# A change to a kernel

A Trainium2 kernel in raw Bass. Each change is traced through the code before it is run; then its result is given, and at the end why.

## The inputs

From the reference program:

~~~python
D_MODEL = 1024
BATCH = 1
SEQ = 256
DEPTH = 1
HEAD_DIM = 64
DA_HEADS = 4
DA_QK = DA_HEADS * 2 * HEAD_DIM
DA_V = DA_HEADS * 2 * HEAD_DIM
NA_HEADS = 8
NA_W = NA_HEADS * HEAD_DIM
GRID_W = 64
NA_ROWS = 8
NA_COLS = 16
Q_BLOCK = 128
D_FF = int(math.ceil(8 * D_MODEL / 3 / 256) * 256)
IN_COLS = 2 * DA_QK + DA_V + 3 * NA_W + 2 * D_MODEL
EPS = 1e-6
NEG = -1e30
MLA_HEADS = 8
MLA_NOPE_DIM = 64
MLA_ROPE_DIM = 32
MLA_QK_DIM = MLA_NOPE_DIM + MLA_ROPE_DIM
MLA_V_DIM = 64
MLA_WIDTH = MLA_HEADS * MLA_V_DIM
MLA_Q_RANK = 384
MLA_KV_RANK = 256
ROPE_THETA = 10000.0
GLA_HEADS = 4
GLA_DV = D_MODEL // 2
GLA_DK = GLA_DV // 2
GLA_HEAD_K = GLA_DK // GLA_HEADS
GLA_HEAD_V = GLA_DV // GLA_HEADS
GLA_GATE_RANK = 16
GLA_GATE_TAU = 16.0
GLA_CHUNK = 64
D_FF_2 = -(-8 * D_MODEL // (3 * 256)) * 256
NORM_EPS = 1e-6
IN_SIZES = (MLA_Q_RANK, MLA_KV_RANK, MLA_ROPE_DIM,
            GLA_DK, GLA_DK, GLA_DV, GLA_GATE_RANK, GLA_DV,
            D_MODEL, D_MODEL)
def setup_inputs(seed=0):
    out = dict(first_inputs(seed))
    for name, value in second_inputs(seed + 1).items():
        if name != "x":
            out[name + "_2"] = value
    return out
def setup_inputs(seed=0):
    import zlib
    import numpy as np
    out = dict(_drawn_inputs(seed))
    spreads = {}
    factors = {'subln_w': 3.056,
     'rpb': 2.714,
     'post_mix_w': 2.982,
     'pre_ffn_w': 3.124,
     'post_ffn_w': 4.538,
     'ln_mix_2': 6.456,
     'mla_norm_cq_2': 8.0,
     'mla_norm_ckv_2': 8.0,
     'gla_b_gate_2': 6.942,
     'gla_norm_2': 8.0,
     'ln_ffn_2': 16.566,
     'final_norm_2': 8.075}
    for name, (base, spread) in spreads.items():
        noise = np.random.default_rng([zlib.crc32(name.encode()), seed]).standard_normal(out[name].shape)
        drawn = base * np.exp(spread * noise) if base else spread * noise
        out[name] = __import__('jax').numpy.asarray(drawn.astype(out[name].dtype))
    for name, factor in factors.items():
        out[name] = (out[name] * factor).astype(out[name].dtype)
    return out
~~~

## The kernel

This version passes the check below. Parts that the changes do not touch are left out, as marked.

~~~python
import math
from contextlib import ExitStack
import concourse.bass as bass
from concourse import mybir
F32 = mybir.dt.float32
F32R = mybir.dt.float32r
I32 = mybir.dt.int32
U32 = mybir.dt.uint32
ALU = mybir.AluOpType
ACT = mybir.ActivationFunctionType
AX = mybir.AxisListType
P = 128
SEQ = 256
TOKS = SEQ // P
D = 1024
KD = D // P
D_FF = 2816
KF = D_FF // P
EPS = 1e-6
FAR = 1e30
BIG = 3e38
DA_HEADS, NA_HEADS, HD = 4, 8, 64
GRID, NA_ROWS, NA_COLS = 64, 8, 16
RPB_ROW, RPB_HEAD = 2 * NA_COLS - 1, (2 * NA_ROWS - 1) * (2 * NA_COLS - 1)
MLA_H, NOPE, ROPE, MLA_QK, MLA_V = 8, 64, 32, 96, 64
Q_RANK, KV_RANK = 384, 256
GLA_H, GLA_DK, GLA_DV, GLA_CHUNK = 4, 64, 128, 64
LEVELS = (32, 16, 8, 4, 2, 1)
RING = 8
RAW = 3
SUPER = [
# ... lines 32 to 57 left out
SC = {s[0]: s for s in SUPER}
FIRST, UNITS = {}, []
# ... lines 60 to 62 left out
def timeline(last=None):
    out = []
    def do(*step):
        return ("do",) + step
    def mm(name, group, tasks=(), lead=0, every=1):
        n = SC[name][2]
        items = [("mm", name, t, kt) for g in range(0, n, group) for t in range(TOKS)
                 for kt in range(g, min(g + group, n))]
        left = list(tasks)
        for i, it in enumerate(items):
            out.append(it)
            if left and i >= lead and (i - lead) % every == 0:
                out.extend(left.pop(0))
        for rest in left:
            out.extend(rest)
    def whole(name, t):
        out.extend(("mm", name, t, kt) for kt in range(SC[name][2]))
    def ffn(up, down, tag):
        out.append(do("norm_turn", tag, 0))
        whole(f"{up}0", 0)
        out.append(do("norm_turn", tag, 1))
        for kt in range(KD):
            out.append(("mm", f"{up}0", 1, kt))
            if kt == 4:
                out.append(do("ffn_turn", f"{up}0", 0))
        for j in range(1, 6):
            name = f"{up}{j}"
            mm(name, 4, [[do("ffn_turn", f"{up}{j - 1}", 1)], [do("ffn_turn", name, 0)]], 4, 11)
        tail = KF - 6
        for kt in range(tail):
            for t in range(TOKS):
                out.append(("mm", down, t, kt))
                if (t, kt) == (0, 2):
                    out.append(do("ffn_turn", f"{up}5", 1))
        for t in range(TOKS):
            out.extend(("mm", down, t, kt) for kt in range(tail, KF))
    out.append(do("norm_turn", "mix", 0))
    whole("qk_a", 0)
    out.append(do("norm_turn", "mix", 1))
    whole("qk_a", 1)
    mm("v_a_q_b", 2, [[do("qk_a_turn", 0)], [do("qk_a_turn", 1)]], 1, 4)
    q = [[] for _ in range(24)]
# ... lines 105 to 124 left out
    mm("gate_a", 1, q[8:16], 1, 2)
    mm("gate_b", 1, q[16:24], 1, 2)
    mm("branch_a", 4)
    mm("branch_b", 4)
    for t in range(TOKS):
        out.append(do("norm_turn", "merged", t))
        whole("out", t)
    ffn("up", "down", "ffn")
    if last == 1:
        return out
    for t in range(TOKS):
        out.append(do("norm_turn", "mix2", t))
        whole("latent", t)
    mm("gla_qkv", 4, [[do("latent_turn", 0)], [do("latent_turn", 1)]], 4, 4)
    mm("gla_og", 4, [[do("gla_qk_turn", 0)], [do("gla_qk_turn", 1)]], 4, 4)
    g = [[] for _ in range(13)]
# ... lines 141 to 163 left out
            m[i + 8].append(do("turn_y", "mla", i // 4))
    mm("gate_b2", 1, m[0:8], 1, 2)
    mm("gla_o", 1, m[8:16], 0, 1)
    mm("mla_o", 4)
    for t in range(TOKS):
        out.append(do("norm_turn", "merged2", t))
        whole("out2", t)
    ffn("up2", "down2", "ffn2")
    return out
def program(nc, known, last, ins, out):
    marks, counts, sems = {}, {}, {}
    steps = timeline(last)
    ctx = ExitStack()
    with ctx:
        def tick(name, key=None, by=1):
            if name not in sems:
                sems[name] = ctx.enter_context(nc.semaphore(name))
            counts[name] = counts.get(name, 0) + by
            marks[name, key] = counts[name]
            return sems[name], by
        def at(name, key=None):
            if name not in sems:
                sems[name] = ctx.enter_context(nc.semaphore(name))
            return sems[name], known.get((name, key), 1) if known else 1
        def last_of(name):
            return sems[name], counts[name]
        def sb(name, shape, dtype=F32, scope=ctx):
            return scope.enter_context(nc.sbuf_tensor(name, shape, dtype))
# ... lines 192 to 194 left out
        row = sb("row", [P, TOKS, D])
        hT = [sb("h_high", [P, KD, SEQ], F32R), sb("h_low", [P, KD, SEQ], F32R)]
# ... lines 197 to 211 left out
        after = sb("sum_after", [P, P])
        lmask = sb("level_mask", [P, 7, GLA_CHUNK])
        def sb1(name, shape, dtype=F32):
            return sb(name, shape, dtype, att1)
# ... lines 216 to 231 left out
        with ExitStack() as s:
# ... lines 233 to 240 left out
            ED = sb("level_decay", [P, 512], F32, s)
            QE = sb("level_q", [P, 2, SEQ], F32, s)
            gz, KE = QE, gl
            AC = sb("gla_attn_parts", [P, 2, 4, GLA_CHUNK], F32, s)
            AT = sb("gla_attn_T", [P, TOKS, 2, 2, 2, GLA_CHUNK], F32, s)
            dchunk = sb("chunk_decay", [P, 2, 4], F32, s)
            ST = sb("gla_states", [P, 3, 2, GLA_DV], F32, s)
# ... lines 248 to 272 left out
        acc = ctx.enter_context(nc.psum_tensor("acc", [P, 4, 512], F32))
        aux = [ctx.enter_context(nc.psum_tensor(f"aux{i}", [P, 512], F32)) for i in range(4)]
        def acc_of(t):
            return acc[:, 2 * t:2 * t + 2, :]
        free_col = [0]
        cols = {}
        def stat(key, n=1):
            if key not in cols:
                cols[key] = free_col[0]
                free_col[0] += n
                assert free_col[0] <= 256
            return stats[:, cols[key]:cols[key] + n]
        def operand(name, kt):
            if name in ("branch_a", "mla_o"):
                return yT, kt
            if name in ("branch_b", "gla_o"):
                return yT, 4 + kt
            if name == "uq":
                return yT, kt
            if name == "ukv":
                return yT, 3 + kt
            if name in ("down", "down2"):
                return (yT, kt) if kt < KD else (fT, kt - KD)
            return hT, kt
        OPERAND_READY = {"qk_a": "mix", "branch_a": "y_da", "branch_b": "y_na", "out": "merged", "up0": "ffn",
# ... lines 298 to 310 left out
        def slot_free(u):
            name, kt = UNITS[u]
            return ("mm_done", (name, TOKS - 1)) if kt == SC[name][2] - 1 else ("weights_used", u)
        def unit_width(name):
            return sum(p_[2] for p_ in SC[name][3])
        def att_q(kind, hb, i):
            qt, n = divmod(i, 4)
            s_ = slice(qt * P, qt * P + P)
            if kind == "mla":
                return qmT[:, 2 * n + hb, s_]
            return (qaT if kind == "da" else qbT)[:, hb, n, s_]
        def att_k(kind, hb, i):
            qt, n = divmod(i, 4)
            if kind == "mla":
                return kmT[:, 2 * n + hb, 0:(qt + 1) * P]
            return (kaT if kind == "da" else kbT)[:, n, :]
        def att_keys(kind, i):
            return (i // 4 + 1) * P if kind == "mla" else SEQ
# ... lines 329 to 332 left out
        def _(sp):
            dram = ins
            for t in range(TOKS):
                sp.dma_start(x[:, t, :], dram["x"][0, t * P:(t + 1) * P, :]).then_inc(*tick("x_loaded", t, 16))
            def bc(ap, n=P):
                return ap.to_broadcast([n, ap.shape[-1]]) if ap.shape[0] == 1 else ap
            def load_small(dst, src, key):
                sp.dma_start(dst, src).then_inc(*tick("small_loaded", key, 16))
            sp.dma_start(gain[:, 0, :], bc(dram["pre_mix_w"])).then_inc(*tick("gain0", "mix", 16))
            def weights(u):
                name, kt = UNITS[u]
                slot = u % RAW
                if u >= RAW:
                    sp.wait_ge(*at("low_ready", u - RAW))
                for m, c, w, d in SC[name][3]:
                    src = dram[SC[name][1][m]][0, kt * P:(kt + 1) * P, c:c + w]
                    sp.dma_start(raw[:, slot, d:d + w], src).then_inc(*tick(f"raw_loaded{slot}", u, 16))
# ... lines 350 to 398 left out
        def _(act):
            split = [0]
            def advance(n):
                while split[0] < min(n, n_units):
                    u = split[0]
                    w = unit_width(UNITS[u][0])
                    act.wait_ge(*at(f"raw_loaded{u % RAW}", u))
                    if u >= RING:
                        act.wait_ge(*at(*slot_free(u - RING)))
                    nc.scalar.activation(hi[:, u % RING, 0:w], raw[:, u % RAW, 0:w], ACT.Copy)\
                        .then_inc(*tick("high_ready", u))
                    split[0] += 1
            def turned_high(key, bank, n, dst, kt0, t):
                act.wait_ge(*at("turned", key))
                nc.scalar.activation(dst[0][:, kt0:kt0 + n, t * P:(t + 1) * P],
                                     aux[bank][:, 0:n * P].rearrange("p (k s) -> p k s", k=n), ACT.Copy)\
                    .then_inc(*tick("turned_high", key))
            def sum_squares(src, junk, key):
                nc.scalar.activation(junk, src, ACT.Square, accum_out=stat(("ss", key))).then_inc(
                    *tick("sumsq", key))
            def pre_norm(tag, t):
                sum_squares(x[:, t, :], row[:, t, :], (tag, t))
            def take(name, t):
                a0, a1 = acc[:, 2 * t, :], acc[:, 2 * t + 1, :]
                if name not in ("branch_a", "branch_b", "gla_o", "mla_o", "out2", "down2"):
                    act.wait_ge(*at("mm_done", (name, t)))
                if name == "qk_a":
                    nc.scalar.activation(row[:, t, :].rearrange("p (b c) -> p b c", b=2), acc_of(t), ACT.Copy)\
                        .then_inc(*tick("acc_act", (name, t)))
                elif name in ("v_a_q_b", "k_b_v_b"):
                    act.wait_ge(*at("turned", ("qk_a", t, 1) if name == "v_a_q_b" else ("q_b", t)))
                    nc.scalar.activation(row[:, t, 0:512], a1 if name == "v_a_q_b" else a0, ACT.Copy)\
                        .then_inc(*tick("acc_act", (name, t)))
                elif name in ("gate_a", "gate_b"):
                    g = gates1[:, int(name == "gate_b"), t, :]
                    act.wait_ge(*at("vec", ("gate_sum", name, t)))
                    nc.scalar.activation(g, g, ACT.Exp, scale=-1.0).then_inc(*tick("act", ("gate_exp", name, t)))
                elif name in ("gate_a2", "gate_b2"):
                    g = (ga2 if name == "gate_a2" else gb2)[:, t, :]
                    nc.scalar.activation(g.rearrange("p (b c) -> p b c", b=2), acc_of(t), ACT.Exp, scale=-1.0)\
                        .then_inc(*tick("acc_act", (name, t)))
                elif name in ("out", "down"):
                    sum_squares(acc_of(t), row[:, t, :].rearrange("p (b c) -> p b c", b=2), ("post_" + name, t))
                elif name.startswith("up"):
                    w = SC[name][3][0][2]
                    if name[-1] != "0":
                        act.wait_ge(*at("turned", (name[:-1] + str(int(name[-1]) - 1), t)))
                    nc.scalar.activation(fe[:, t, 0:w], a0[:, 0:w], ACT.Exp, scale=-1.0)\
                        .then_inc(*tick("act", ("ffn_exp", name, t)))
                elif name == "latent":
                    sum_squares(a0[:, 0:Q_RANK], row[:, t, 0:Q_RANK], ("cq", t))
                    sum_squares(a1[:, 0:KV_RANK], row[:, t, Q_RANK:Q_RANK + KV_RANK], ("ckv", t))
                elif name == "gla_qkv":
                    nc.scalar.activation(gqk[:, t, :], a0, ACT.Copy).then_inc(*tick("acc_act", (name, t)))
                elif name == "gla_og":
                    nc.scalar.activation(lr[:, t, :], a1[:, 0:16], ACT.Copy).then_inc(*tick("act", ("lr", t)))
                    nc.scalar.activation(sil[:, t, :], a0, ACT.Exp, scale=-1.0)\
                        .then_inc(*tick("act", ("og_exp", t)))
                elif name == "uq":
                    act.wait_ge(*at("turned", ("latent", t, 1)))
                    nc.scalar.activation(row[:, t, 0:768].rearrange("p (b c) -> p b c", b=2),
                                         acc_of(t)[:, :, 0:384], ACT.Copy, scale=-1.0)\
                        .then_inc(*tick("acc_act", (name, t)))
                elif name == "ukv":
                    nc.scalar.activation(
                        ktm[:, t, :, 0:NOPE].rearrange("p (b h) d -> p b h d", b=2),
                        acc_of(t).rearrange("p b (h d) -> p b h d", d=P)[:, :, :, 0:NOPE], ACT.Copy)\
                        .then_inc(*tick("acc_act", (name, t)))
                nxt = {"out": "ffn", "down": "mix2", "out2": "ffn2", "down2": "final"}.get(name)
                if nxt and not (last == 1 and name == "down"):
                    act.wait_ge(*at("residual", (name, t)))
                    pre_norm(nxt, t)
            GAIN0 = {"mix": ("ffn", "pre_ffn_w"), "ffn": ("mix2", "ln_mix_2"), "mix2": ("ffn2", "ln_ffn_2")}
            GAIN1 = {"ffn": ("down", "post_ffn_w"), "mix2": ("final", "final_norm_2")}
            def step(kind, *a):
                if kind == "norm_turn":
                    tag, t = a
                    for b in range(2):
                        turned_high((tag, t, b), 2 * t + b, 4, hT, 4 * b, t)
                    if t == TOKS - 1:
                        for n, table in enumerate((GAIN0, GAIN1)):
                            if tag in table:
# ... lines 481 to 506 left out
                elif kind == "score":
                    kind, i = a
                    n = att_keys(kind, i)
                    T = probs[kind]
# ... lines 511 to 594 left out
                        nc.scalar.activation(dst[:, 4 * (b % 2):4 * (b % 2) + 4, t * P:(t + 1) * P],
                                             aux[b][0:MLA_QK, :].rearrange("p (k s) -> p k s", k=4), ACT.Copy)\
                            .then_inc(*tick("turned_out", ("mla", t, b)))
            act.wait_ge(*at("vec", "sin_args"))
            nc.scalar.activation(sin[:, :, :], sin[:, :, :], ACT.Sin)
            for n in range(2):
                i = nc.scalar.activation(cos2[:, :, n, :], angle[:, :, :], ACT.Sin)
            i.then_inc(*tick("act", "rotary"))
            for t in range(TOKS):
                act.wait_ge(*at("x_loaded", t))
                pre_norm("mix", t)
            act.wait_ge(*at("vec", "lambda_dots"))
            nc.scalar.activation(lam[:, 0:2], lam[:, 0:2], ACT.Exp).then_inc(*tick("act", "lambda_exp"))
            for i, st in enumerate(steps):
                if st[0] == "mm":
# ... lines 610 to 615 left out
        def _(pe):
            reader = {}
            acc_reader = {}
            def operand_key(tag, t):
                if tag.startswith("y_"):
                    return ("y", tag[2:], t)
                return (tag, t, 1)
            def into(bank):
                if bank in reader:
                    pe.wait_ge(*at(*reader[bank]))
            def turn(key, bank, tiles, read):
                into(bank)
                for n, src in enumerate(tiles):
                    w = src.shape[-1]
                    i = nc.tensor.transpose(aux[bank][0:w, n * P:(n + 1) * P], src, ident[:, :])
                i.then_inc(*tick("turned", key))
                reader[bank] = read
            def slices(ap, n):
                return [ap[:, k * P:(k + 1) * P] for k in range(n)]
            ACC_READ = {"qk_a": ("acc_act",), "v_a_q_b": ("acc_act", "acc_vec"), "k_b_v_b": ("acc_act", "acc_vec"),
# ... lines 636 to 665 left out
            def step(kind, *a):
# ... lines 667 to 700 left out
                elif kind == "turn_p":
                    kind, i = a
                    T = probs[kind]
# ... lines 704 to 849 left out
        def _(dve):
            split = [0]
            def advance(n):
                while split[0] < min(n, n_units):
                    u = split[0]
                    w = unit_width(UNITS[u][0])
                    dve.wait_ge(*at("high_ready", u))
                    nc.vector.tensor_tensor(lo[:, u % RING, 0:w], raw[:, u % RAW, 0:w],
                                            hi[:, u % RING, 0:w].bitcast(F32), ALU.subtract)\
                        .then_inc(*tick("low_ready", u))
                    split[0] += 1
            def then(i):
                i.then_inc(*tick("vec_chain"))
                dve.wait_ge(*last_of("vec_chain"))
            def signal(i, name, key, wait=False):
                i.then_inc(*tick(name, key))
                if wait:
                    dve.wait_ge(*last_of(name))
            def turned_low(key, bank, n, dst, kt0, t):
                dve.wait_ge(*at("turned_high", key))
                s = slice(t * P, (t + 1) * P)
                nc.vector.tensor_tensor(dst[1][:, kt0:kt0 + n, s],
                                        aux[bank][:, 0:n * P].rearrange("p (k s) -> p k s", k=n),
                                        dst[0][:, kt0:kt0 + n, s].bitcast(F32), ALU.subtract)\
                    .then_inc(*tick("turned_low", key))
            def normed(tag, t, g):
                dve.wait_ge(*at("rstd", (tag, t)))
                dve.wait_ge(*at(f"gain{g}", tag))
                nc.vector.scalar_tensor_tensor(row[:, t, :], x[:, t, :], stat(("rstd", (tag, t))), gain[:, g, :],
                                               ALU.mult, ALU.mult).then_inc(*tick("normed", (tag, t)))
            late = []
            def reciprocals():
                while late:
                    g, key = late.pop(0)
                    dve.wait_ge(*at("pool", ("gate_sum1", *key)))
                    signal(nc.vector.reciprocal(g, g), "vec", ("gate", *key))
            def bcast(ap, n):
                return ap.rearrange("p (k o) -> p k o", o=1).to_broadcast([P, ap.shape[1], n])
            def take(name, t):
                a0, a1 = acc[:, 2 * t, :], acc[:, 2 * t + 1, :]
                reciprocals()
                dve.wait_ge(*at("mm_done", (name, t)))
                two = lambda ap: ap.rearrange("p (b c) -> p b c", b=2)
                if name == "v_a_q_b":
                    signal(nc.vector.tensor_copy(va[:, t, :], a0), "acc_vec", (name, t))
                elif name == "k_b_v_b":
                    signal(nc.vector.tensor_copy(vb[:, t, :], a1), "acc_vec", (name, t))
                elif name == "gla_qkv":
                    signal(nc.vector.tensor_copy(gv[:, t, :], a1), "acc_vec", (name, t))
                elif name in ("gate_a", "gate_b"):
                    g = gates1[:, int(name == "gate_b"), t, :]
                    dve.wait_ge(*at("gate_bias"))
                    i = nc.vector.tensor_tensor(two(g), acc_of(t), two(g), ALU.add)
                    i.then_inc(*tick("vec", ("gate_sum", name, t)))
                    late.append((g, (name, t)))
                elif name in ("gate_a2", "gate_b2"):
                    late.append(((ga2 if name == "gate_a2" else gb2)[:, t, :], (name, t)))
                elif name in ("branch_a", "gla_o"):
                    g = gates1[:, 0, t, :] if name == "branch_a" else gb2[:, t, :]
                    dve.wait_ge(*at("vec", ("gate", {"branch_a": "gate_a", "gla_o": "gate_b2"}[name], t)))
                    signal(nc.vector.tensor_tensor(two(row[:, t, :]), acc_of(t), two(g), ALU.mult),
                           "acc_vec", (name, t))
                elif name in ("branch_b", "mla_o"):
                    g = gates1[:, 1, t, :] if name == "branch_b" else ga2[:, t, :]
                    dve.wait_ge(*at("vec", ("gate", {"branch_b": "gate_b", "mla_o": "gate_a2"}[name], t)))
                    signal(nc.vector.tensor_tensor(two(g), acc_of(t), two(g), ALU.mult), "acc_vec", (name, t), True)
                    signal(nc.vector.tensor_tensor(row[:, t, :], row[:, t, :], g, ALU.add),
                           "merged", ("merged" if name == "branch_b" else "merged2", t))
                elif name in ("out", "down"):
# ... lines 919 to 930 left out
                elif name.startswith("up"):
                    w = SC[name][3][0][2]
                    e = fe[:, t, 0:w]
                    dve.wait_ge(*at("act", ("ffn_exp", name, t)))
                    then(nc.vector.tensor_scalar(e, e, 1.0, None, ALU.add))
                    then(nc.vector.reciprocal(e, e))
                    then(nc.vector.tensor_tensor(e, a0[:, 0:w], e, ALU.mult))
                    signal(nc.vector.tensor_tensor(e, a1[:, 0:w], e, ALU.mult), "acc_vec", (name, t))
                elif name == "latent":
                    dve.wait_ge(*at("small2_loaded"))
                    for key, g, s, src in (("cq", cq_w, slice(0, Q_RANK), a0[:, 0:Q_RANK]),
# ... lines 942 to 953 left out
                    then(nc.vector.tensor_tensor(kr[:, t, 1, :], r[:, 0, 1, :], r[:, 1, 1, :], ALU.add))
                elif name == "gla_og":
                    s = sil[:, t, :]
                    dve.wait_ge(*at("act", ("og_exp", t)))
                    then(nc.vector.tensor_scalar(s, s, 1.0, None, ALU.add))
                    then(nc.vector.reciprocal(s, s))
                    signal(nc.vector.tensor_tensor(s, a0, s, ALU.mult), "acc_vec", (name, t))
                elif name == "uq":
                    dve.wait_ge(*at("acc_act", (name, t)))
                    q = row[:, t, 0:768].rearrange("p (h d) -> p h d", h=MLA_H)[:, :, NOPE:MLA_QK]
                    c = cos2[:, t, :, :].rearrange("p a b -> p (a b)").rearrange("p (o d) -> p o d", o=1)\
                        .to_broadcast([P, MLA_H, ROPE])
                    s = sin[:, t, :].rearrange("p (o d) -> p o d", o=1).to_broadcast([P, MLA_H, 16])
                    A = rt[:, 0, :, :, :].rearrange("p h a d -> p h (a d)")
                    B = rt[:, 1, :, :, :].rearrange("p h a d -> p h (a d)")
# ... lines 969 to 981 left out
                    signal(nc.vector.tensor_copy(ktm[:, t, :, NOPE:MLA_QK], k), "vec", ("k_rotated", t))
# ... lines 983 to 985 left out
            def step(kind, *a):
                if kind == "norm_turn":
                    tag, t = a
                    for b in range(2):
                        turned_low((tag, t, b), 2 * t + b, 4, hT, 4 * b, t)
                elif kind == "qk_a_turn":
                    t, = a
                    dve.wait_ge(*at("turned", ("qk_a", t, 0)))
                    for c in range(2):
                        s = slice(c * HD, c * HD + HD)
# ... lines 996 to 1000 left out
                elif kind == "score":
                    kind, i = a
                    qt, n = divmod(i, 4)
                    T = probs[kind]
# ... lines 1005 to 1026 left out
                elif kind == "combine":
                    i, = a
                    T = T1[:, i % 2, :]
# ... lines 1030 to 1133 left out
                    signal(nc.vector.tensor_tensor(o, aux[t].rearrange("p (h d) -> p h d", h=4),
                                                   bcast(stat(("rstd", ("gla", t)), 4), P), ALU.mult),
                           "vec", ("gla_heads", t))
            for i in range(16):
                m = nc.vector.memset(inv[:, i:i + 1], 1.0 / (10000.0 ** (i / 16)))
            for n in range(4):
                m = nc.vector.memset(stat("q_scale", 4)[:, n:n + 1], -HD ** -0.5 * 4.0 ** (n + 1))
# ... lines 1141 to 1162 left out
                                                   op1=ALU.add, accum_out=lam[:, n:n + 1])
                signal(m, "vec", "lambda_dots")
            nc.vector.tensor_scalar(sub_w[:, :], sub_w[:, :], 0.8, None, ALU.mult)
            for t in range(TOKS):
                normed("mix", t, 0)
            dve.wait_ge(*at("pool", "iota"))
            nc.vector.scalar_tensor_tensor(dist[:, :, :], dist[:, :, :], -1.0, dist[:, :, :], ALU.mult, ALU.max)
            dve.wait_ge(*at("act", "lambda_exp"))
            then(nc.vector.tensor_tensor(lam[:, 2:3], lam[:, 0:1], lam[:, 1:2], ALU.subtract))
            signal(nc.vector.tensor_scalar(lam[:, 2:3], lam[:, 2:3], 0.8 - 0.6, None, ALU.add), "vec", "lambda", True)
# ... lines 1173 to 1176 left out
                        take(*finish[i])
                else:
                    step(*st[1:])
            reciprocals()
        @block.gpsimd
        def _(pool):
            g = nc.gpsimd
            def then(i):
                i.then_inc(*tick("pool_chain"))
                pool.wait_ge(*last_of("pool_chain"))
            def done(i, name, key):
                i.then_inc(*tick(name, key))
                pool.wait_ge(*last_of(name))
            def rstd(sem, key, n, width=1):
                pool.wait_ge(*at(sem, key))
                ms = stat(("ms", key), width)
                then(g.tensor_scalar(ms, stat(("ss", key), width), 1.0 / n, EPS, ALU.mult, ALU.add))
                done(g.tensor_tensor(stat(("rstd", key), width), ms, half[:, 0:width], ALU.pow), "rstd", key)
            def take(name, t):
                if name in ("gate_a", "gate_b"):
                    gt = gates1[:, int(name == "gate_b"), t, :]
                    pool.wait_ge(*at("act", ("gate_exp", name, t)))
                    done(g.tensor_scalar(gt, gt, 1.0, 1.0, ALU.mult, ALU.add), "pool", ("gate_sum1", name, t))
                elif name in ("gate_a2", "gate_b2"):
                    gt = (ga2 if name == "gate_a2" else gb2)[:, t, :]
                    pool.wait_ge(*at("acc_act", (name, t)))
                    done(g.tensor_scalar(gt, gt, 1.0, 1.0, ALU.mult, ALU.add), "pool", ("gate_sum1", name, t))
                elif name in ("out", "down"):
                    rstd("sumsq", ("post_" + name, t), D)
                elif name == "latent":
                    rstd("sumsq", ("cq", t), Q_RANK)
                    rstd("sumsq", ("ckv", t), KV_RANK)
                elif name == "gla_og":
                    pool.wait_ge(*at("acc_vec", (name, t)))
                    s = sil[:, t, :].rearrange("p (h d) -> p h d", h=4)
                    done(g.tensor_tensor(s, s, gln_w.rearrange("p (o d) -> p o d", o=1).to_broadcast([P, 4, GLA_DV]),
                                    ALU.mult), "pool", ("silu", t))
                nxt = {"out": "ffn", "down": "mix2", "out2": "ffn2", "down2": "final"}.get(name)
                if nxt and not (last == 1 and name == "down"):
                    rstd("sumsq", (nxt, t), D)
            def step(kind, *a):
                if kind == "da_norm":
                    rstd("sumsq_vec", ("da", a[0]), GLA_DV, 4)
                elif kind == "decay_logits":
                    pool.wait_ge(*at("act", "exp_abs_z"))
                    done(g.tensor_scalar(gz[:, :, :], gz[:, :, :], 1.0, 1.0, ALU.mult, ALU.add), "pool", "one_plus")
                elif kind == "decay_sums":
                    pool.wait_ge(*at("act", "qdec_exp"))
                    for hb in range(2):
                        s = slice(hb * 64, hb * 64 + 64)
                        done(g.tensor_tensor(qdec[s, hb, :, :], qdec[s, hb, :, :], gqT[s, :, :], ALU.mult), "pool", "qdec")
                    pool.wait_ge(*at("act", "kdec_exp"))
                    done(g.tensor_tensor(kdec[:, :, :], kdec[:, :, :], gqk[:, :, 256:512], ALU.mult), "pool", "kdec")
                elif kind == "gla_decay":
                    n, = a
                    pool.wait_ge(*at("act", ("level_exp", n)))
                    if n:
                        pool.wait_ge(*at("gla_done", ("level", n)))
                    e = ED.rearrange("p (f s) -> p f s", f=2)
                    done(g.tensor_tensor(QE[:, :, :], gqT[:, :, :], e, ALU.mult), "pool", ("level_qk", n))
                    done(g.tensor_tensor(KE[:, :, :], gkT[:, :, :], e, ALU.mult), "pool", ("level_qk", n))
                elif kind == "gla_state":
                    pool.wait_ge(*at("vec", ("level", len(LEVELS))))
                    for c in range(2):
                        s = slice(c * 64, c * 64 + 64)
                        for hb in range(2):
                            done(g.tensor_copy(AT[s, :, :, hb, c, :].rearrange("p t f i -> p (t f) i"), AC[s, hb, :, :]), "pool", "attn_blocks")
                elif kind == "gla_output":
                    t, = a
                    rstd("sumsq_vec", ("gla", t), GLA_DV, 4)
                    pool.wait_ge(*at("vec", ("gla_heads", t)))
                    pool.wait_ge(*at("pool", ("silu", t)))
                    done(g.tensor_tensor(ob2[:, t, :], ob2[:, t, :], sil[:, t, :], ALU.mult), "pool", ("y", "gla", t))
# ... lines 1250 to 1315 left out
_INS = ['x', 'pre_mix_w', 'w_in', 'b_gate', 'lambda_q1', 'lambda_k1', 'lambda_q2', 'lambda_k2', 'subln_w', 'rpb',
# ... lines 1317 to 1320 left out
LAST = 2
def kernel(**inputs):
# ... lines 1323 to 1327 left out
    for _ in range(2):
        nc = _bacc.Bacc("TRN2", target_bir_lowering=False, num_devices=1)
        arrays, args = {}, {}
        for name in _INS:
# ... lines 1332 to 1336 left out
            args[name] = nc.dram_tensor(f"in_{name}_dram", a.shape, _mybir.dt.from_np(a.dtype),
                                        kind="ExternalInput").ap()
        out = nc.dram_tensor("out_0_dram", (1, SEQ, D), _mybir.dt.float32, kind="ExternalOutput").ap()
# ... lines 1340 to 1343 left out
~~~

## The check

Each version is built for the chip and then run in the instruction-level simulator with its race detector on. The run must end, and the outputs must be finite and agree with the reference within bounds. A version can fail by a data race, a semaphore race, a deadlock, NaN or inf, wrong values, a read of memory that it has not written, or a refusal by the build. The simulator fills memory that was never written with NaN and refuses most reads of bytes that still belong to an earlier tile.

## Change 1, to the kernel above

~~~diff
--- before.py
+++ after.py
@@ -75,12 +75,13 @@
                 out.extend(left.pop(0))
         for rest in left:
             out.extend(rest)
-    def whole(name, t):
-        out.extend(("mm", name, t, kt) for kt in range(SC[name][2]))
-    def ffn(up, down, tag):
-        out.append(do("norm_turn", tag, 0))
-        whole(f"{up}0", 0)
-        out.append(do("norm_turn", tag, 1))
+    def whole(name, t, inside=None, behind=6):
+        for kt in range(SC[name][2]):
+            out.append(("mm", name, t, kt))
+            if inside and kt == behind:
+                out.append(inside)
+    def ffn(up, down, tag, nxt):
+        whole(f"{up}0", 0, do("norm_turn", tag, 1))
         for kt in range(KD):
             out.append(("mm", f"{up}0", 1, kt))
             if kt == 4:
@@ -95,10 +96,12 @@
                 if (t, kt) == (0, 2):
                     out.append(do("ffn_turn", f"{up}5", 1))
         for t in range(TOKS):
-            out.extend(("mm", down, t, kt) for kt in range(tail, KF))
+            for kt in range(tail, KF):
+                out.append(("mm", down, t, kt))
+                if nxt and (t, kt) == (1, KF - 1):
+                    out.append(do("norm_turn", nxt, 0))
     out.append(do("norm_turn", "mix", 0))
-    whole("qk_a", 0)
-    out.append(do("norm_turn", "mix", 1))
+    whole("qk_a", 0, do("norm_turn", "mix", 1), 3)
     whole("qk_a", 1)
     mm("v_a_q_b", 2, [[do("qk_a_turn", 0)], [do("qk_a_turn", 1)]], 1, 4)
     q = [[] for _ in range(24)]
@@ -125,16 +128,15 @@
     mm("gate_a", 1, q[8:16], 1, 2)
     mm("gate_b", 1, q[16:24], 1, 2)
     mm("branch_a", 4)
-    mm("branch_b", 4)
-    for t in range(TOKS):
-        out.append(do("norm_turn", "merged", t))
-        whole("out", t)
-    ffn("up", "down", "ffn")
+    whole("branch_b", 0)
+    whole("branch_b", 1, do("norm_turn", "merged", 0), 2)
+    whole("out", 0, do("norm_turn", "merged", 1), 3)
+    whole("out", 1, do("norm_turn", "ffn", 0), 7)
+    ffn("up", "down", "ffn", None if last == 1 else "mix2")
     if last == 1:
         return out
-    for t in range(TOKS):
-        out.append(do("norm_turn", "mix2", t))
-        whole("latent", t)
+    whole("latent", 0, do("norm_turn", "mix2", 1), 7)
+    whole("latent", 1)
     mm("gla_qkv", 4, [[do("latent_turn", 0)], [do("latent_turn", 1)]], 4, 4)
     mm("gla_og", 4, [[do("gla_qk_turn", 0)], [do("gla_qk_turn", 1)]], 4, 4)
     g = [[] for _ in range(13)]
@@ -164,11 +166,11 @@
             m[i + 8].append(do("turn_y", "mla", i // 4))
     mm("gate_b2", 1, m[0:8], 1, 2)
     mm("gla_o", 1, m[8:16], 0, 1)
-    mm("mla_o", 4)
-    for t in range(TOKS):
-        out.append(do("norm_turn", "merged2", t))
-        whole("out2", t)
-    ffn("up2", "down2", "ffn2")
+    whole("mla_o", 0)
+    whole("mla_o", 1, do("norm_turn", "merged2", 0), 2)
+    whole("out2", 0, do("norm_turn", "merged2", 1), 3)
+    whole("out2", 1, do("norm_turn", "ffn2", 0), 7)
+    ffn("up2", "down2", "ffn2", None)
     return out
 def program(nc, known, last, ins, out):
     marks, counts, sems = {}, {}, {}
@@ -408,11 +410,11 @@
                     nc.scalar.activation(hi[:, u % RING, 0:w], raw[:, u % RAW, 0:w], ACT.Copy)\
                         .then_inc(*tick("high_ready", u))
                     split[0] += 1
-            def turned_high(key, bank, n, dst, kt0, t):
+            def turned_high(key, bank, n, dst, kt0, t, scale=1.0):
                 act.wait_ge(*at("turned", key))
                 nc.scalar.activation(dst[0][:, kt0:kt0 + n, t * P:(t + 1) * P],
-                                     aux[bank][:, 0:n * P].rearrange("p (k s) -> p k s", k=n), ACT.Copy)\
-                    .then_inc(*tick("turned_high", key))
+                                     aux[bank][:, 0:n * P].rearrange("p (k s) -> p k s", k=n), ACT.Copy,
+                                     scale=scale).then_inc(*tick("turned_high", key))
             def sum_squares(src, junk, key):
                 nc.scalar.activation(junk, src, ACT.Square, accum_out=stat(("ss", key))).then_inc(
                     *tick("sumsq", key))
@@ -432,10 +434,10 @@
                 elif name in ("gate_a", "gate_b"):
                     g = gates1[:, int(name == "gate_b"), t, :]
                     act.wait_ge(*at("vec", ("gate_sum", name, t)))
-                    nc.scalar.activation(g, g, ACT.Exp, scale=-1.0).then_inc(*tick("act", ("gate_exp", name, t)))
+                    nc.scalar.activation(g, g, ACT.Tanh, scale=0.5).then_inc(*tick("act", ("gate", name, t)))
                 elif name in ("gate_a2", "gate_b2"):
                     g = (ga2 if name == "gate_a2" else gb2)[:, t, :]
-                    nc.scalar.activation(g.rearrange("p (b c) -> p b c", b=2), acc_of(t), ACT.Exp, scale=-1.0)\
+                    nc.scalar.activation(g.rearrange("p (b c) -> p b c", b=2), acc_of(t), ACT.Tanh, scale=0.5)\
                         .then_inc(*tick("acc_act", (name, t)))
                 elif name in ("out", "down"):
                     sum_squares(acc_of(t), row[:, t, :].rearrange("p (b c) -> p b c", b=2), ("post_" + name, t))
@@ -443,8 +445,8 @@
                     w = SC[name][3][0][2]
                     if name[-1] != "0":
                         act.wait_ge(*at("turned", (name[:-1] + str(int(name[-1]) - 1), t)))
-                    nc.scalar.activation(fe[:, t, 0:w], a0[:, 0:w], ACT.Exp, scale=-1.0)\
-                        .then_inc(*tick("act", ("ffn_exp", name, t)))
+                    nc.scalar.activation(fe[:, t, 0:w], a0[:, 0:w], ACT.Tanh, scale=0.5)\
+                        .then_inc(*tick("act", ("ffn_tanh", name, t)))
                 elif name == "latent":
                     sum_squares(a0[:, 0:Q_RANK], row[:, t, 0:Q_RANK], ("cq", t))
                     sum_squares(a1[:, 0:KV_RANK], row[:, t, Q_RANK:Q_RANK + KV_RANK], ("ckv", t))
@@ -452,8 +454,8 @@
                     nc.scalar.activation(gqk[:, t, :], a0, ACT.Copy).then_inc(*tick("acc_act", (name, t)))
                 elif name == "gla_og":
                     nc.scalar.activation(lr[:, t, :], a1[:, 0:16], ACT.Copy).then_inc(*tick("act", ("lr", t)))
-                    nc.scalar.activation(sil[:, t, :], a0, ACT.Exp, scale=-1.0)\
-                        .then_inc(*tick("act", ("og_exp", t)))
+                    nc.scalar.activation(sil[:, t, :], a0, ACT.Tanh, scale=0.5)\
+                        .then_inc(*tick("act", ("og_tanh", t)))
                 elif name == "uq":
                     act.wait_ge(*at("turned", ("latent", t, 1)))
                     nc.scalar.activation(row[:, t, 0:768].rearrange("p (b c) -> p b c", b=2),
@@ -474,7 +476,8 @@
                 if kind == "norm_turn":
                     tag, t = a
                     for b in range(2):
-                        turned_high((tag, t, b), 2 * t + b, 4, hT, 4 * b, t)
+                        turned_high((tag, t, b), 2 * t + b, 4, hT, 4 * b, t,
+                                    0.5 if tag.startswith("merged") else 1.0)
                     if t == TOKS - 1:
                         for n, table in enumerate((GAIN0, GAIN1)):
                             if tag in table:
@@ -595,14 +598,15 @@
                         nc.scalar.activation(dst[:, 4 * (b % 2):4 * (b % 2) + 4, t * P:(t + 1) * P],
                                              aux[b][0:MLA_QK, :].rearrange("p (k s) -> p k s", k=4), ACT.Copy)\
                             .then_inc(*tick("turned_out", ("mla", t, b)))
+            for t in range(TOKS):
+                act.wait_ge(*at("x_loaded", t))
+                pre_norm("mix", t)
+            advance(2)
             act.wait_ge(*at("vec", "sin_args"))
             nc.scalar.activation(sin[:, :, :], sin[:, :, :], ACT.Sin)
             for n in range(2):
                 i = nc.scalar.activation(cos2[:, :, n, :], angle[:, :, :], ACT.Sin)
             i.then_inc(*tick("act", "rotary"))
-            for t in range(TOKS):
-                act.wait_ge(*at("x_loaded", t))
-                pre_norm("mix", t)
             act.wait_ge(*at("vec", "lambda_dots"))
             nc.scalar.activation(lam[:, 0:2], lam[:, 0:2], ACT.Exp).then_inc(*tick("act", "lambda_exp"))
             for i, st in enumerate(steps):
@@ -865,29 +869,22 @@
                 i.then_inc(*tick(name, key))
                 if wait:
                     dve.wait_ge(*last_of(name))
-            def turned_low(key, bank, n, dst, kt0, t):
+            def turned_low(key, bank, n, dst, kt0, t, scale=1.0):
                 dve.wait_ge(*at("turned_high", key))
                 s = slice(t * P, (t + 1) * P)
-                nc.vector.tensor_tensor(dst[1][:, kt0:kt0 + n, s],
-                                        aux[bank][:, 0:n * P].rearrange("p (k s) -> p k s", k=n),
-                                        dst[0][:, kt0:kt0 + n, s].bitcast(F32), ALU.subtract)\
+                nc.vector.scalar_tensor_tensor(dst[1][:, kt0:kt0 + n, s],
+                                               aux[bank][:, 0:n * P].rearrange("p (k s) -> p k s", k=n), scale,
+                                               dst[0][:, kt0:kt0 + n, s].bitcast(F32), ALU.mult, ALU.subtract)\
                     .then_inc(*tick("turned_low", key))
             def normed(tag, t, g):
                 dve.wait_ge(*at("rstd", (tag, t)))
                 dve.wait_ge(*at(f"gain{g}", tag))
                 nc.vector.scalar_tensor_tensor(row[:, t, :], x[:, t, :], stat(("rstd", (tag, t))), gain[:, g, :],
                                                ALU.mult, ALU.mult).then_inc(*tick("normed", (tag, t)))
-            late = []
-            def reciprocals():
-                while late:
-                    g, key = late.pop(0)
-                    dve.wait_ge(*at("pool", ("gate_sum1", *key)))
-                    signal(nc.vector.reciprocal(g, g), "vec", ("gate", *key))
             def bcast(ap, n):
                 return ap.rearrange("p (k o) -> p k o", o=1).to_broadcast([P, ap.shape[1], n])
             def take(name, t):
                 a0, a1 = acc[:, 2 * t, :], acc[:, 2 * t + 1, :]
-                reciprocals()
                 dve.wait_ge(*at("mm_done", (name, t)))
                 two = lambda ap: ap.rearrange("p (b c) -> p b c", b=2)
                 if name == "v_a_q_b":
@@ -901,18 +898,18 @@
                     dve.wait_ge(*at("gate_bias"))
                     i = nc.vector.tensor_tensor(two(g), acc_of(t), two(g), ALU.add)
                     i.then_inc(*tick("vec", ("gate_sum", name, t)))
-                    late.append((g, (name, t)))
-                elif name in ("gate_a2", "gate_b2"):
-                    late.append(((ga2 if name == "gate_a2" else gb2)[:, t, :], (name, t)))
                 elif name in ("branch_a", "gla_o"):
                     g = gates1[:, 0, t, :] if name == "branch_a" else gb2[:, t, :]
-                    dve.wait_ge(*at("vec", ("gate", {"branch_a": "gate_a", "gla_o": "gate_b2"}[name], t)))
-                    signal(nc.vector.tensor_tensor(two(row[:, t, :]), acc_of(t), two(g), ALU.mult),
-                           "acc_vec", (name, t))
+                    dve.wait_ge(*at(*(("act", ("gate", "gate_a", t)) if name == "branch_a" else
+                                      ("acc_act", ("gate_b2", t)))))
+                    signal(nc.vector.scalar_tensor_tensor(two(row[:, t, :]), two(g), 1.0, acc_of(t), ALU.add,
+                                                          ALU.mult), "acc_vec", (name, t))
                 elif name in ("branch_b", "mla_o"):
                     g = gates1[:, 1, t, :] if name == "branch_b" else ga2[:, t, :]
-                    dve.wait_ge(*at("vec", ("gate", {"branch_b": "gate_b", "mla_o": "gate_a2"}[name], t)))
-                    signal(nc.vector.tensor_tensor(two(g), acc_of(t), two(g), ALU.mult), "acc_vec", (name, t), True)
+                    dve.wait_ge(*at(*(("act", ("gate", "gate_b", t)) if name == "branch_b" else
+                                      ("acc_act", ("gate_a2", t)))))
+                    signal(nc.vector.scalar_tensor_tensor(two(g), two(g), 1.0, acc_of(t), ALU.add, ALU.mult),
+                           "acc_vec", (name, t), True)
                     signal(nc.vector.tensor_tensor(row[:, t, :], row[:, t, :], g, ALU.add),
                            "merged", ("merged" if name == "branch_b" else "merged2", t))
                 elif name in ("out", "down"):
@@ -931,11 +928,10 @@
                 elif name.startswith("up"):
                     w = SC[name][3][0][2]
                     e = fe[:, t, 0:w]
-                    dve.wait_ge(*at("act", ("ffn_exp", name, t)))
-                    then(nc.vector.tensor_scalar(e, e, 1.0, None, ALU.add))
-                    then(nc.vector.reciprocal(e, e))
-                    then(nc.vector.tensor_tensor(e, a0[:, 0:w], e, ALU.mult))
-                    signal(nc.vector.tensor_tensor(e, a1[:, 0:w], e, ALU.mult), "acc_vec", (name, t))
+                    dve.wait_ge(*at("act", ("ffn_tanh", name, t)))
+                    then(nc.vector.scalar_tensor_tensor(e, e, 1.0, a0[:, 0:w], ALU.add, ALU.mult))
+                    signal(nc.vector.scalar_tensor_tensor(e, e, 0.5, a1[:, 0:w], ALU.mult, ALU.mult),
+                           "acc_vec", (name, t))
                 elif name == "latent":
                     dve.wait_ge(*at("small2_loaded"))
                     for key, g, s, src in (("cq", cq_w, slice(0, Q_RANK), a0[:, 0:Q_RANK]),
@@ -954,10 +950,10 @@
                     then(nc.vector.tensor_tensor(kr[:, t, 1, :], r[:, 0, 1, :], r[:, 1, 1, :], ALU.add))
                 elif name == "gla_og":
                     s = sil[:, t, :]
-                    dve.wait_ge(*at("act", ("og_exp", t)))
-                    then(nc.vector.tensor_scalar(s, s, 1.0, None, ALU.add))
-                    then(nc.vector.reciprocal(s, s))
-                    signal(nc.vector.tensor_tensor(s, a0, s, ALU.mult), "acc_vec", (name, t))
+                    dve.wait_ge(*at("act", ("og_tanh", t)))
+                    signal(nc.vector.scalar_tensor_tensor(s, s, 1.0, a0, ALU.add, ALU.mult), "acc_vec", (name, t))
+                    if t == 0:
+                        signal(nc.vector.tensor_scalar(gln_w[:, :], gln_w[:, :], 0.5, None, ALU.mult), "vec", "gln")
                 elif name == "uq":
                     dve.wait_ge(*at("acc_act", (name, t)))
                     q = row[:, t, 0:768].rearrange("p (h d) -> p h d", h=MLA_H)[:, :, NOPE:MLA_QK]
@@ -987,7 +983,8 @@
                 if kind == "norm_turn":
                     tag, t = a
                     for b in range(2):
-                        turned_low((tag, t, b), 2 * t + b, 4, hT, 4 * b, t)
+                        turned_low((tag, t, b), 2 * t + b, 4, hT, 4 * b, t,
+                                   0.5 if tag.startswith("merged") else 1.0)
                 elif kind == "qk_a_turn":
                     t, = a
                     dve.wait_ge(*at("turned", ("qk_a", t, 0)))
@@ -1134,6 +1131,9 @@
                     signal(nc.vector.tensor_tensor(o, aux[t].rearrange("p (h d) -> p h d", h=4),
                                                    bcast(stat(("rstd", ("gla", t)), 4), P), ALU.mult),
                            "vec", ("gla_heads", t))
+            for t in range(TOKS):
+                normed("mix", t, 0)
+            advance(2)
             for i in range(16):
                 m = nc.vector.memset(inv[:, i:i + 1], 1.0 / (10000.0 ** (i / 16)))
             for n in range(4):
@@ -1163,8 +1163,6 @@
                                                    op1=ALU.add, accum_out=lam[:, n:n + 1])
                 signal(m, "vec", "lambda_dots")
             nc.vector.tensor_scalar(sub_w[:, :], sub_w[:, :], 0.8, None, ALU.mult)
-            for t in range(TOKS):
-                normed("mix", t, 0)
             dve.wait_ge(*at("pool", "iota"))
             nc.vector.scalar_tensor_tensor(dist[:, :, :], dist[:, :, :], -1.0, dist[:, :, :], ALU.mult, ALU.max)
             dve.wait_ge(*at("act", "lambda_exp"))
@@ -1177,7 +1175,6 @@
                         take(*finish[i])
                 else:
                     step(*st[1:])
-            reciprocals()
         @block.gpsimd
         def _(pool):
             g = nc.gpsimd
@@ -1193,21 +1190,14 @@
                 then(g.tensor_scalar(ms, stat(("ss", key), width), 1.0 / n, EPS, ALU.mult, ALU.add))
                 done(g.tensor_tensor(stat(("rstd", key), width), ms, half[:, 0:width], ALU.pow), "rstd", key)
             def take(name, t):
-                if name in ("gate_a", "gate_b"):
-                    gt = gates1[:, int(name == "gate_b"), t, :]
-                    pool.wait_ge(*at("act", ("gate_exp", name, t)))
-                    done(g.tensor_scalar(gt, gt, 1.0, 1.0, ALU.mult, ALU.add), "pool", ("gate_sum1", name, t))
-                elif name in ("gate_a2", "gate_b2"):
-                    gt = (ga2 if name == "gate_a2" else gb2)[:, t, :]
-                    pool.wait_ge(*at("acc_act", (name, t)))
-                    done(g.tensor_scalar(gt, gt, 1.0, 1.0, ALU.mult, ALU.add), "pool", ("gate_sum1", name, t))
-                elif name in ("out", "down"):
+                if name in ("out", "down"):
                     rstd("sumsq", ("post_" + name, t), D)
                 elif name == "latent":
                     rstd("sumsq", ("cq", t), Q_RANK)
                     rstd("sumsq", ("ckv", t), KV_RANK)
                 elif name == "gla_og":
                     pool.wait_ge(*at("acc_vec", (name, t)))
+                    pool.wait_ge(*at("vec", "gln"))
                     s = sil[:, t, :].rearrange("p (h d) -> p h d", h=4)
                     done(g.tensor_tensor(s, s, gln_w.rearrange("p (o d) -> p o d", o=1).to_broadcast([P, 4, GLA_DV]),
                                     ALU.mult), "pool", ("silu", t))
~~~

### Trace

1. Hunks in order.
- `whole` gains `inside`/`behind`. `ffn` loses its opening `norm_turn tag 0`, moves `norm_turn tag 1` inside `up0` t=0, and can emit `norm_turn nxt 0` at its end.
- `qk_a`, `branch_b`, `out`, `latent`, `mla_o`, `out2`: norm turns move (`hT`, `row`, aux banks 2t and 2t+1).
- ACT: `turned_high` gets `scale`; gates, ffn and og use Tanh at scale 0.5; keys become `("gate",…)`, `ffn_tanh`, `og_tanh`.
- ACT start: sum of squares and `advance(2)` come ahead of the sine.
- DVE: `turned_low` becomes `scalar_tensor_tensor`; `reciprocals` and `late` go; branch, up and gla_og arithmetic is rewritten; `gln_w` is halved in place; `normed("mix")` and `advance(2)` move to the start.
- Pool: gate additions go; a wait on `("vec","gln")` is added.

2. Are all norm turns still emitted, once each and before use? `whole` appends `inside` when `kt == behind`. With 8 tiles for `qk_a`, `out`, `up0` and `latent`, and 4 for `branch_b` and `mla_o`, the values 3, 7, 6 and 2 all occur.
- mix: 0 before `qk_a` 0, 1 after its kt 3.
- merged: 0 after `branch_b` 1 kt 2, 1 after `out` 0 kt 3.
- ffn: 0 after `out` 1 kt 7, 1 after `up0` 0 kt 6.
- mix2: 0 after `down` (1, 21), 1 after `latent` 0 kt 7.
- merged2 and ffn2 likewise; with `nxt=None` the second ffn emits nothing.
Each t is turned before the first matmul of that t. `mm("branch_b", 4)` with n=4 gave t0 kt 0..3, then t1 kt 0..3, so two `whole` calls keep the matmul order.

3. Does an early turn overwrite `hT` still being read? merged 0 writes columns 0:128. `branch_b` reads `yT`, so the last `hT` readers are the gate matmuls. ACT starts with `act.wait_ge(*at("turned", key))`, and the PE transposes were issued after the gate matmuls; the Trainium skill's TensorE page states that MATMULs start and complete in program order, and that a transpose is a MATMUL. merged 1 writes 128:256 while `out` 0 reads 0:128. ffn 0 writes 0:128 after `out` 1 has been issued, whose operand is 128:256. ffn 1 writes 128:256 while `up0` 0 reads 0:128. All are disjoint or ordered.

4. Does an early turn wait on work placed behind it? For merged 0 PE needs `merged` for t=0, signalled in DVE `take("branch_b", 0)`. That take is tied to the end of the t=0 matmuls, which precedes `branch_b` 1 kt 0. It waits for `mm_done` and the gate, both earlier. The resulting `row[:,0]` is read by PE while DVE next writes `row[:,1]`. For merged 1, `take("branch_b", 1)` follows kt 3 of t=1, before `out` 0 kt 3. ffn 0 and mix2 keep their old place relative to matmuls.

5. Could the weight ring close a cycle? `slot_free(u - 8)` needs the t=1 use of the older unit. At `branch_b` 1 kt 2, PE has issued kt 0..2 of t=1 before stopping for merged 0, so those slots free without the turn. The other turns are the same distance or earlier than before; `latent` and ffn 0 have not moved against matmuls. The exact lookahead is in left-out lines 610 to 615, but no printed line makes an earlier turn wait for a later split.

6. Aux banks: merged 0 uses 0 and 1, merged 1 uses 2 and 3, ffn 1 uses 2 and 3. `turn` calls `into(bank)`, which waits for `reader[bank]`, so each previous reader is awaited whatever the order. ACT, PE, DVE and Pool walk the one `steps` list, so the counts for `turned`, `turned_high` and `turned_low` stay aligned.

7. Gate arithmetic. sigmoid(z) = 0.5(1 + tanh(z/2)). ACT writes tanh(0.5·sum) for gate_a and gate_b, where the sum includes the bias, and tanh(0.5·acc) for gate_a2 and gate_b2. DVE computes `(g + 1.0) * acc`; merged is therefore doubled. `turned_high` rounds 0.5·aux, and `turned_low` computes aux·0.5 − high: the same 0.5 under `tag.startswith("merged")`, which also covers merged2. Halving is exact, so the split loses nothing. Other callers get 1.0.

8. Gate waits: `branch_a` waits `("act", ("gate","gate_a",t))`, ticked by ACT; `gla_o` waits `("acc_act", ("gate_b2",t))`, `mla_o` `("acc_act", ("gate_a2",t))`, both ticked. The removed block carried Pool and DVE hops, whose only printed purpose was the in-place +1 and reciprocal; those writes vanish too. The second add in `branch_b` follows `signal(..., True)`, which waits. The gate_sum tick on `vec` remains for ACT.

9. FFN: (tanh + 1)·a0, then ·0.5·a1: silu(a0)·a1. The first operation is inside `then`, so the second reads finished data. Each instruction has one PSUM tensor and one SBUF tensor, as the PSUM page demands. `ffn_tanh` is awaited under the name ACT ticks.

10. gla_og: `sil` = (tanh + 1)·a0, doubled, and `gln_w` is halved once at t=0. Pool waits `acc_vec` and `("vec","gln")` before multiplying, so t=0 and t=1 both see the halved weight. Was `gln_w` loaded before DVE writes it? DVE passed `dve.wait_ge(*at("small2_loaded"))` in `latent`, earlier. The load line is left out, but Pool's former printed read waited only on DVE's `acc_vec`, so this wait is the visible path that ordered it.

11. Startup order. ACT: `x_loaded`, sumsq, `advance(2)` waits `raw_loaded0` and `raw_loaded1`. Units 0 and 1 need no `low_ready`, since `u >= RAW` is false. DVE: `normed` waits `rstd` (Pool, from sumsq) and the gain; then `advance(2)` waits `high_ready`. ACT waits `sin_args` only afterwards, and DVE reaches it after `advance(2)`. No printed cycle. The open question is whether Pool's prologue waits on DVE before rstd of mix, for instance for `half`; those lines are left out.

12. Does DVE setup use `row` as scratch, now after `normed`? Lambda dots formerly ran unsynchronised with ACT's junk write to `row`, so they cannot have used it in the passing version. The sine-argument lines are left out and could in principle; the separate `angle` and `sin` buffers make that unsupported.

13. Legality: Copy with a scale already occurs in `uq`; `scalar_tensor_tensor` with an immediate and a three-dimensional view already occurs for `dist`. An fp32r output with a PSUM input was in the old `tensor_tensor`. Shapes match: `two(g)` and `acc_of(t)` are both [128, 2, 512].

14. Weighing: arithmetic, key names and turn order all close. The riskiest access is the early `normed("mix")` write to `row`, closed in the printed lines by `rstd`, which depends on ACT's `sumsq`. Remaining doubt lies in the left-out prologues, where a hang would be the likely form. The forecast is a pass.

Verdict before the run: it passes the check (chance of passing: 79 in 100).

### Result

The version failed with a semaphore race.

~~~text
SemaphoreRace: Activation (I-869) waits for semaphore $100 x_loaded >= 16, which can be met by SP (I-52) (incremented it to 16) and also by SP (I-53) (incremented it to 32): on hardware the wait may pass after either.
~~~

## Trying a fix

The message concerns ACT's wait I-869 for x_loaded >= 16, the t=0 pass of the loop ahead of pre_norm("mix", t). SP issues two x loads, I-52 and I-53, back to back, and each adds 16 to the one semaphore. SP waits for nothing between them, so I-53's increments are ordered neither after ACT's wait nor after I-52's. Parts of both can make 16 before x[:, 0, :] has landed. The change moved this loop ahead of the wait for sin_args; the order that covered it there likely rests on left-out lines. A repair must count both increments: 32, the mark of t = TOKS - 1. A semaphore for each t would also do, but a left-out use of x_loaded could break. The raw_loaded waits differ: SP's low_ready wait orders the next load of a slot.

~~~diff
--- before.py
+++ after.py
@@ -600,5 +600,5 @@
                             .then_inc(*tick("turned_out", ("mla", t, b)))
             for t in range(TOKS):
-                act.wait_ge(*at("x_loaded", t))
+                act.wait_ge(*at("x_loaded", TOKS - 1))
                 pre_norm("mix", t)
             advance(2)
~~~

Both passes of the loop now wait for 32, which only the full completion of both x loads can reach, so no uncounted increment remains. The loads need nothing from ACT, so the longer wait closes no cycle, and the early sums of squares stay in place. The remaining risk is a second fault behind this one: another wait in the left-out setup that lost its cover, or a hazard of the moved norm turns. A pass is more likely than not. Chance of passing: 72 in 100.

The patched version passed the check.

The run confirms that counting both loads clears the message and that no second fault showed in the check; the patched version was not run on a chip. The patch cures the fault but adds more order than needed: `pre_norm("mix", 0)` now waits for the load of `x[:, 1, :]` too, so that possible overlap is given up. The reason against one semaphore per load, a possible left-out use of `x_loaded`, is a guess. The sentence that a repair "must count both increments" is too strong: with one semaphore per load, each wait has only its own load to count.

## Why change 1 failed

For a wait on a DMA semaphore, an increment of a DMA that can be in flight then and that the wait does not count is safe when it is ordered after the wait or after the increments that the wait counted; otherwise it races. The Trainium skill's page "DMA: Bandwidth & Descriptors" has the hardware side: engines finish independently. Before the change, ACT first passed `act.wait_ge(*at("vec", "sin_args"))`; whether that gave a real order or only timing, the printed lines do not show. On a chip (not run), ACT could square stale parts of `x[:, 0, :]`, giving a wrong `rstd`.

The trace in hindsight. Step 11 went wrong: "ACT: `x_loaded`, sumsq, `advance(2)`" was examined only for a cycle. It took the moved wait as sound without asking which increments could meet it. The diff showed the `sin_args` wait falling from before this wait to after it, which was the place to ask.

Step 14 looked at the wrong access: it calls the early `normed("mix")` write to `row` the riskiest. The order it gives for that write, through `sumsq` and `rstd`, holds; what had lost its order was ACT's earlier read of `x[:, 0, :]`. The step named a hang in the prologues as the likely failure; the message shows none, and the patched version ended its run. The arithmetic and turn-order steps (2 to 10) name no fault, and the patched version keeps those lines unchanged.

To carry over. When a wait on a DMA semaphore is moved earlier past other waits, list every DMA that increments that semaphore and can be in flight then. A threshold that leaves some of their increments out shows which load has landed only if those increments are ordered after the wait or after the increments that it counts.
